# A change to a kernel

A Trainium2 kernel in raw Bass. Each change is traced through the code before it is run; then its result is given, and at the end why.

## The inputs

From the reference program:

~~~python
D_MODEL = 1024
BATCH = 1
SEQ = 512
DEPTH = 1
HEAD_DIM = 64
ATTN_HEADS = 8
ATTN_W = ATTN_HEADS * HEAD_DIM
CONV_W = 256
MEM_HEADS = 4
MEM_W = MEM_HEADS * HEAD_DIM
MIX_W = ATTN_W + CONV_W + MEM_W
N_MEM = 256
DILATED_PATTERNS = ((128, 1), (512, 4), (2048, 16))
ROPE_THETA = 500000.0
ROT_DIM = HEAD_DIM // 4
CONV_K = 31
FFN_CONV_K = 3
D_FF = 2816
IN_COLS = 3 * ATTN_W + 2 * CONV_W + MEM_W
SPLITS = (ATTN_W, 2 * ATTN_W, 3 * ATTN_W, 3 * ATTN_W + 2 * CONV_W)
NORM_EPS = 1e-6
NEG_INF = -1e30
DEPTH_2 = 2
FOX_HEADS = 8
NSA_HEADS = 8
NSA_KV_HEADS = 2
NSA_GROUP = NSA_HEADS // NSA_KV_HEADS
CMP_BLOCK = 32
CMP_STRIDE = 16
CMP_HIDDEN = 4 * HEAD_DIM
SEL_BLOCK = 64
SEL_TOPK = 16
WINDOW = 512
Q_BLOCK = 128
ROPE_DIM = HEAD_DIM // 4
D_FF_2 = 4 * D_MODEL
RMS_EPS = 1e-6
FORGET_BIAS_INIT = 3.0
FORCE_SCORE = 1e6
NEG_BIG = -1e30
FOX_W = FOX_HEADS * HEAD_DIM
NSA_W = NSA_HEADS * HEAD_DIM
KV_W = NSA_KV_HEADS * HEAD_DIM
D_IN = sum(SPLITS_2)
def setup_inputs(seed=0):
    out = dict(first_inputs(seed))
    for name, value in second_inputs(seed + 1).items():
        if name != "x":
            out[name + "_2"] = value
    return out
def setup_inputs(seed=0):
    import zlib
    import numpy as np
    out = dict(_drawn_inputs(seed))
    spreads = {}
    factors = {'mix_norm_g': 6.98,
     'mem_norm_g': 8.0,
     'q_norm_g': 8.0,
     'k_norm_g': 8.0,
     'mq_norm_g': 8.0,
     'mk_norm_g': 8.0,
     'conv_dw_b': 4.167,
     'conv_ln_g': 6.126,
     'conv_ln_b': 7.287,
     'ffn_norm_g': 3.717,
     'ffn_dw_b': 3.722,
     'norm_mix_2': 7.44,
     'b_forget_2': 5.378,
     'cmp_pos_2': 8.0,
     'cmp_b1_2': 8.0,
     'cmp_b2_2': 8.0,
     'norm_mlp_2': 3.831,
     'norm_final_2': 2.867}
    for name, (base, spread) in spreads.items():
        noise = np.random.default_rng([zlib.crc32(name.encode()), seed]).standard_normal(out[name].shape)
        drawn = base * np.exp(spread * noise) if base else spread * noise
        out[name] = __import__('jax').numpy.asarray(drawn.astype(out[name].dtype))
    for name, factor in factors.items():
        out[name] = (out[name] * factor).astype(out[name].dtype)
    return out
~~~

## The kernel

This version passes the check below. Parts that the changes do not touch are left out, as marked.

~~~python
import numpy as np
import concourse.bass as bass
from concourse import mybir
from contextlib import ExitStack
P = 128
S = 512
D = 1024
DC = D // P
HD = 64
NMEM = 256
CONV_K, CONV_W = 31, 256
HALO = CONV_K // 2
FF1, FF2 = 2816, 4096
LAYERS = 2
CMP_LEN, CMP_STEP = 32, 16
NCMP = (S - CMP_LEN) // CMP_STEP + 1
EPS = 1e-6
BIG = 1e30
TT = S // P
RING = 3
# ... lines 21 to 45 left out
def build(nc, xT, memT, positions, wstream, params, fconst, bconst, lncount, trig2, out):
# ... lines 47 to 50 left out
    with ctx:
        KIB = 1024
        base = 16512
        def at(name, shape, dtype, offset):
            return nc.alloc_sbuf_tensor_at(name, [P, *shape], dtype, offset=base + offset)
        def sem(name):
            return ctx.enter_context(nc.semaphore(name))
# ... lines 58 to 64 left out
        R = 84 * KIB
        T = R + 88 * KIB
# ... lines 67 to 69 left out
        qm = at("qm", [2, S], f32, R + 32 * KIB)
        km = at("km", [2, NMEM], f32, R + 36 * KIB)
# ... lines 72 to 84 left out
        cos1 = at("cos1", [S], f32, R + 79 * KIB)
        sin1 = at("sin1", [S], f32, R + 81 * KIB)
        mem_x = at("mem_x", [DC, NMEM], f32, R)
        mn_hi = at("mn_hi", [DC, NMEM], f32r, R + 51 * KIB)
        mn_lo = at("mn_lo", [DC, NMEM], f32r, R + 59 * KIB)
# ... lines 90 to 96 stand in the diff
        hid1_lo = at("hid1_lo", [22, S], f32r, R + 44 * KIB)
        qa = at("qa", [4, S], f32, R)
        ka = at("ka", [4, S], f32, R + 8 * KIB)
        va = at("va", [TT, 512], f32, R + 24 * KIB)
        qb = at("qb", [4, S], f32, R + 32 * KIB)
        ksw = at("ksw", [2, S], f32, R + 40 * KIB)
# ... lines 103 to 113 left out
        cprob = at("cprob", [8, 32], f32, R + 63 * KIB)
        cprobT = at("cprobT", [TT, 256], f32, R + 84 * KIB)
# ... lines 116 to 124 stand in the diff
        mx_hi, mx_lo = mx[:, :, 0, :], mx[:, :, 1, :]
        ya_hi = at("ya_hi", [4, S], f32r, R + 68 * KIB)
# ... lines 127 to 134 left out
        ri = at("ri", [S], f32, T + 6 * KIB)
        tmp = at("tmp", [3, S], f32, T + 8 * KIB)
        t1 = at("t1", [S], f32, T + 14 * KIB)
# ... lines 138 to 144 left out
        Q = T + 16 * KIB
# ... lines 146 to 151 left out
        neg_g = at("neg_g", [2], f32, Q)
# ... lines 153 to 158 left out
        ident, rot, headmean, mean1024, mean256 = (fc[:, i * P:(i + 1) * P] for i in range(5))
# ... lines 160 to 166 left out
        def pcol(name, i=0, n=1):
            a = PAR[name][0] + i
            return par[:, a:a + n]
        ps = [ctx.enter_context(nc.psum_tensor(f"bank{i}", [P, S], f32)) for i in range(8)]
        w_loaded = [sem(f"w_loaded{i}") for i in range(RING)]
        wake_set, zero_set, w_rounded, w_split, blocks_done = sem("wake_set"), sem("zero_set"), sem("w_rounded"), sem("w_split"), sem("blocks_done")
        x_loaded = [sem(f"x_loaded{n}") for n in range(4)]
        mem_loaded, par_loaded, mask_loaded, pos_loaded, lnc_loaded = (
            sem(n) for n in ("mem_loaded", "par_loaded", "mask_loaded", "pos_loaded", "lnc_loaded"))
        norm_sq, norm_sum, norm_rt, norm_hi, norm_lo = (
            sem(n) for n in ("norm_sq", "norm_sum", "norm_rt", "norm_hi", "norm_lo"))
# ... lines 178 to 191 stand in the diff
        scored, row_min, row_exp, row_sum, p_scaled, p_turned, p_kept, pv_done = (
            sem(n) for n in ("scored", "row_min", "row_exp", "row_sum", "p_scaled", "p_turned", "p_kept",
                             "pv_done"))
        conv_taps, ln_sum, ln_centred, ln_sq, ln_rt, ln_full, ln_hi, ln_lo = (
            sem(n) for n in ("conv_taps", "ln_sum", "ln_centred", "ln_sq", "ln_rt", "ln_full", "ln_hi", "ln_lo"))
        ln_ri, ln_row = sem("ln_ri"), sem("ln_row")
        o_hi, o_lo = sem("o_hi"), sem("o_lo")
# ... lines 199 to 201 left out
        fg_turned, fg_abs, fg_exp, fg_log, fg_cum, fg_parts = (
# ... lines 203 to 211 left out
        tiles, taken = [], {"act": 0, "dve": 0, "w1": 0}
# ... lines 213 to 216 left out
        def tile(kind, i, block, n, bank=None):
            who = TAKER[kind]
            taken[who] += 1
            tiles.append((kind, i, block, n, len(tiles) % 4 if bank is None else bank, who, taken[who]))
            return len(tiles) - 1
        IN1 = []
        for n, (kind, i) in enumerate(IN1_ORDER):
# ... lines 224 to 229 stand in the diff
        OUT1 = [tile("add", m, B_OUT1 + m, 1) for m in range(DC)]
        UP1 = [tile(("fg", "fu")[i % 2], i // 2, B_UP1 + i, 1) for i in range(44)]
        DN1 = [tile("add", m, B_DOWN1 + DOWN1_BLOCKS * m, DOWN1_BLOCKS) for m in range(DC)]
        HEAD2 = [("gate", 0), ("kz", 0), ("cmp", 0), ("kz", 1), ("cmp", 1), ("kz", 2), ("kz", 3)]
        TURN2 = [[("qr", i) for i in range(4)], [("kr", 0), ("kr", 1), ("v", 4), ("v", 5)],
                 [("v", i) for i in range(4)], [("cp", i) for i in range(4)]]
# ... lines 236 to 252 left out
                ph[f"down{half}"] = [tile("add", m, u + 16 + 2 * m, 2) for m in range(DC)]
            LIN.append(ph)
        def idx_of_rope(t):
            return tiles[t][1] + (4 if tiles[t][0] == "kr" else 0)
        def filled(t):
            return tiles[t][2] + tiles[t][3]
        def took(t):
            return {"act": act_took, "dve": dve_took, "w1": w1_took}[tiles[t][5]], tiles[t][6]
# ... lines 261 to 274 left out
        NORM_G = {0: "mix_g", 1: "mem_g", 2: "ffn_g", 3: "norm_mix0", 4: "norm_mlp0", 5: "norm_mix1",
# ... lines 276 to 288 left out
        def width(u):
            kind, _, t = units[u][:3]
# ... lines 291 to 302 left out
        def output(u):
            kind, h, t = units[u][:3]
            cols_ = slice(t * P, (t + 1) * P)
# ... lines 306 to 309 left out
        def group_output(u):
            _, h, t = units[u][:3]
            t2 = units[u + 2][2]
            both, row = ((ya_hi, ya_lo), h // 2) if units[u][0] == "fox" else ((yn_hi, yn_lo), h % 4)
# ... lines 314 to 330 left out
        def _(sp):
# ... lines 332 to 337 left out
            def load(slot, b, unsplit_before=False):
                if unsplit_before:
                    sp.wait_ge(blocks_done, b + (1 - RING))
                else:
                    sp.wait_ge(w_split, b + (1 - RING))
                sp.dma_start(w_raw[:, slot, :], wstream[b]).then_inc(w_loaded[slot], 16)
            for b in range(RING, SINES_AT):
                load(b % RING, b)
            sp.wait_ge(trig_packed, 1)
# ... lines 347 to 354 stand in the diff
                    load(b0 % RING, b0, unsplit_before=True)
                    b0 += 1
# ... lines 357 to 371 left out
        def _(pool):
# ... lines 373 to 394 left out
            def scale_gate(l):
                b = GATE_BLOCK[l]
                slot = b % RING
# ... lines 398 to 402 left out
                g_ = pcol(NORM_G[3 + 2 * l], 0, DC)
                nc.gpsimd.tensor_tensor(gate_weights(slot).rearrange("p (c n) -> p c n", n=32), w_, bass.AP(g_.tensor, g_.offset, [g_.ap[0], [1, DC], [0, 32]]),
                                        ALU.mult).then_inc(w_split, 1)
            for n, (b0, b1) in enumerate(RUNS):
# ... lines 407 to 412 left out
                if b1 < NBLOCKS:
                    with pool.Fori(0, 4) as turn:
                        for j in range(6):
                            slot, loads = (b1 + j) % RING, turn * 2 + ((b1 + j) // RING + 1)
# ... lines 417 to 424 left out
        def _(pe):
            last_on_bank = {}
            def linear(t, hi, lo, cols_, chunks, ready=None, first_chunk=0, last=True, base=0, part=None):
                kind, i, block_, n, bank, _, _ = tiles[t]
# ... lines 429 to 481 left out
            def linear_gate(t, n):
                _, _, block_, _, bank, _, _ = tiles[t]
# ... lines 484 to 497 left out
            def linear_w1(t, half):
                _, n, block_, _, bank, _, _ = tiles[t]
# ... lines 500 to 520 left out
            def norm_mean_half(n, part, cols_=S):
# ... lines 522 to 530 left out
                src = (sq if n != 1 else sqm)[:, last, :] if part else (acc if n != 1 else accm)[:, :]
# ... lines 532 to 548 left out
            def linear_pair(ta, tb, ready, n=None):
                for c in range(DC):
                    linear(ta, hn_hi, hn_lo, S, DC, ready, part=(c, c + 1))
                    linear(tb, hn_hi, hn_lo, S, DC, part=(c, c + 1))
                    if n is not None and c == 3:
                        norm_rows(n)
            def turn_tile(src, bank, n, rows=P):
                for t in range(n):
# ... lines 557 to 572 stand in the diff
                    _, h, t = units[u][:3]
                    w = width(u)
                    if u - u0 < 4:
                        pe.wait_ge(*freed[u - u0])
                    elif in_place(u - 4):
# ... lines 578 to 582 left out
                for u in range(i, i + n):
                    _, h, t = units[u][:3]
# ... lines 585 to 606 left out
            def values(j):
                kind, _, t = units[j][:3]
# ... lines 609 to 747 left out
            for i in range(len(IN1) + 2):
                if i < len(IN1):
                    t = IN1[i]
                    if tiles[t][0] in ("km", "vm"):
                        linear(t, mn_hi, mn_lo, NMEM, DC, (norm_lo, DC) if tiles[t][:2] == ("km", 0) else None)
# ... lines 753 to 776 left out
                if 0 <= i - 1 < len(IN1):
                    t = IN1[i - 1]
                    w = tokens(t)
                    if t in QK:
                        pe.wait_ge(qk_sq, QK[t] + 1)
                        if QK[t]:
                            pe.wait_ge(qk_ri, QK[t])
                        for c in range(w // P):
# ... lines 785 to 793 stand in the diff
                            pe.wait_ge(v_kept, TURNED[t])
                        else:
                            pe.wait_ge(norm_acc, 2 * (DC - 2))
                        turn_tile(vt1[:, TURNED[t] % 2, :], 6, w // P).then_inc(v_turned, 1)
                if 0 <= i - 2 < len(IN1) and IN1[i - 2] in QK:
                    t = IN1[i - 2]
# ... lines 800 to 811 left out
            for t in OUT1[0:2]:
                linear(t, mix_hi, mix_lo, S, DC, part=(4, DC))
# ... lines 814 to 816 left out
            for t in UP1[2:]:
# ... lines 818 to 824 stand in the diff
                on_bank = {tiles[t][4]: t for t in jobs}
# ... lines 826 to 839 stand in the diff
                        turn_tile(sq[:, v_done % 2, :], 6, TT).then_inc(v_turned, 1)
                        v_done += 1
                for i in range(len(jobs) + 2):
                    if i == 0:
                        pe.wait_ge(mask_loaded, 16)
                    if i < len(jobs) and tiles[jobs[i]][0] == "w1":
# ... lines 846 to 863 left out
                    elif i < len(jobs) - 1 and i > 2 and tiles[jobs[i - 1]][0] == "w1":
# ... lines 865 to 875 left out
                        if tiles[jobs[i - 2]][0] == "w1":
                            linear_w1(jobs[i - 2], 1)
                    if 0 <= i - 1 < len(jobs) and not (i < len(jobs) and tiles[jobs[i]][0] == "w1"):
# ... lines 879 to 888 left out
                    if i == 15:
                        pe.wait_ge(*took(ph["cmp"][1]))
                        for g in range(2):
                            for f in range(2):
                                mm = nc.tensor.matmul(ps[4][:, g * NCMP:(g + 1) * NCMP], pcol(f"w2_k{l}", f * P, P),
                                                      hidc[:, 0, f, g * NCMP:(g + 1) * NCMP], start=f == 0, stop=f == 1)
# ... lines 895 to 901 stand in the diff
                        pe.wait_ge(*took(ph["cmp"][3]))
                        pe.wait_ge(v_kept, v_done)
# ... lines 904 to 949 left out
        def _(act):
            A = nc.scalar.activation
# ... lines 952 to 1011 left out
            def exp_row(u):
                kind, w = units[u][0], width(u)
                act.wait_ge(row_min, u + 1)
                src = srow[:, u % 4, :] if kind == "b1" else s_bank(u)[:, 0:w]
                k = col_of(u)
                ins = A(exponentials(u), src, ACT.Exp, scale=-1.0, bias=cols[:, 0, k:k + 1], accum_out=cols[:, 1, k:k + 1])
                if kind not in GATED:
                    ins.then_inc(row_exp, 1)
                else:
                    ins.then_inc(row_sum, 1)
                    act.wait_ge(row_sum, sum(1 for v in units[:u + 1] if v[0] in GATED))
                    _, h, t = units[u][:3]
# ... lines 1024 to 1069 left out
            def compressed_exp(u0, t):
# ... lines 1071 to 1074 left out
                A(cprob[:, :, 0:NCMP], crow[:, 0:8 * NCMP].rearrange("p (h n) -> p h n", h=8), ACT.Exp,
                  scale=-1.0).then_inc(c_exp, 1)
# ... lines 1077 to 1082 stand in the diff
            norm_first_squares(0, x)
            act.wait_ge(mem_loaded, 16)
            norm_first(1, mem_x, mn_hi)
            norm_first_root(0)
# ... lines 1087 to 1093 stand in the diff
                        act.wait_ge(ln_centred, c + 1)
                        A(sqc[:, c, :], conv_acc[:, c, :], ACT.Square).then_inc(ln_sq, 1)
                    act.wait_ge(ln_sum, 2)
                    A(lnr[:, :], ps[3][:, 0:TT], ACT.Sqrt, bias=pcol("eps")).then_inc(ln_rt, 1)
                    exp_row(0)
                if i == len(IN1):
# ... lines 1100 to 1107 left out
                if i < len(IN1):
                    t = IN1[i]
                    kind, idx, _, _, bank = tiles[t][:5]
                    w = tokens(t)
                    if kind == "gg":
                        act.wait_ge(rs_applied, SCALED[t])
                        if idx:
                            act.wait_ge(*took(IN1[0]))
                        A(tmp[:, 2, :], ps[bank][:, :], ACT.Sigmoid).then_inc(act_took, 1)
                    elif t in QK:
                        e = QK[t]
                        act.wait_ge(blocks_done, filled(t))
# ... lines 1120 to 1136 stand in the diff
                        if TURNED[t] >= 2:
                            act.wait_ge(v_turned, TURNED[t] - 1)
                        A(vt1[:, TURNED[t] % 2, 0:w], ps[bank][:, 0:w], ACT.Copy).then_inc(act_took, 1)
                if 1 <= i:
                    t = IN1[i - 1]
                    kind, idx = tiles[t][:2]
                    w = tokens(t)
                    if t in QK:
# ... lines 1145 to 1150 stand in the diff
                        if e:
                            act.wait_ge(qk_row, e)
                        else:
                            act.wait_ge(*took(IN1[2]))
                        col = cols[:, 1, half]
                        A(tmp[:, 2, 0:w].rearrange("p (n d) -> p n d", d=HD),
                          bass.AP(col.tensor, col.offset, [col.ap[0], [1, n8], [0, HD]]), ACT.Copy).then_inc(qk_wide, 1)
                    if t in TURNED:
# ... lines 1159 to 1163 left out
                        for c in range(w // P):
                            d = v1[:, c, idx * P:(idx + 1) * P] if kind == "v" else vm[:, c, idx * P:(idx + 1) * P]
                            at_ = c if kind == "v" else TT + c
                            ins = A(d, ps[6][:, c * P:(c + 1) * P], ACT.Copy, scale=cols[:, 2, at_:at_ + 1])
# ... lines 1168 to 1175 left out
            for j in range(22 + 1):
                for k in range(2):
                    if j < 22:
# ... lines 1179 to 1183 left out
                        A(yrow[:, (2 * j + k) % 4, :], ps[tiles[t][4]][:, :], ACT.Identity, scale=pcol("ffn_w", 3 * ch + 1),
                          bias=pcol("ffn_b", ch)).then_inc(ff_lin, 1)
                    p_ = j - 1
                    if p_ >= 0 and k == 0:
                        act.wait_ge(*took(UP1[2 * p_]))
                        A(yrow[:, (2 * p_) % 4, :], yrow[:, (2 * p_) % 4, :], ACT.Silu).then_inc(ff_silu, 1)
# ... lines 1190 to 1196 stand in the diff
                act.dma_start(cs2[:, :, :], trig2).then_inc(trig2_loaded, 16)
                jobs = ph["in"]
                for i in range(len(jobs) + 1):
# ... lines 1200 to 1208 stand in the diff
                            A(ka[:, idx, :], src[:, :], ACT.Copy).then_inc(act_took, 1)
                        elif kind == "v":
                            vi = v_done + V_SEQ[idx]
                            act.wait_ge(v_turned, vi - 1)
                            A(sq[:, vi % 2, :], src[:, :], ACT.Copy).then_inc(act_took, 1)
# ... lines 1214 to 1223 stand in the diff
                            for g in range(2):
                                A(cmp_t[0:64, g, :], src[64 * g:64 * g + 64, :], ACT.Copy)
                                ins = A(cmp_t[64:128, g, 0:S - 1], src[64 * g:64 * g + 64, 1:S], ACT.Copy)
                            ins.then_inc(act_took, 1)
                    if i >= 1:
                        t = jobs[i - 1]
                        kind, idx = tiles[t][:2]
# ... lines 1231 to 1235 left out
                    if i >= 2 and tiles[jobs[i - 2]][0] == "w1" and tiles[jobs[i - 2]][1] % 2:
                        t = jobs[i - 2]
                        kv = tiles[t][1] // 2
                        act.wait_ge(blocks_done, filled(t))
                        A(w1sum[:, :], ps[7][:, kv * 256:(kv + 1) * 256], ACT.Copy).then_inc(w1_kept, 1)
                        act.wait_ge(w1_folded, 2 * l + kv + 1)
                        for f in range(2):
                            a_ = P + (2 * kv + f) * 2 * NCMP
                            A(hidc[:, kv, f, :], ps[4][:, a_:a_ + 2 * NCMP], ACT.Gelu_apprx_tanh,
                              bias=pcol(f"b1_{'kv'[kv]}{l}", f)).then_inc(w1_took, 1)
# ... lines 1246 to 1252 stand in the diff
                    act.wait_ge(mix_full, DC * l + m + 1)
                    A(mx_hi[:, m, :], tmp[:, m % 3, :], ACT.Copy, scale=0.5).then_inc(mix_rounded, 1)
                norm_ahead(4 + 2 * l, ph["out"])
                for half in range(2):
                    for i, t in enumerate(ph[f"up{half}"]):
                        n = 22 + 32 * l + 16 * half + i
                        act.wait_ge(*took(t))
# ... lines 1260 to 1271 left out
        def _(dve):
            V = nc.vector
            chain = [0]
            def link(ins):
                chain[0] += 1
                ins.then_inc(dve_chain, 1)
                dve.wait_ge(dve_chain, chain[0])
# ... lines 1279 to 1292 left out
            def scale(t):
                dve.wait_ge(blocks_done, filled(t))
                bank = ps[tiles[t][4]]
# ... lines 1296 to 1478 left out
            ang, turns, red = (angle[:, i, :] for i in range(3))
# ... lines 1480 to 1485 left out
            for c_ in (C1, C2, C3):
                link(V.scalar_tensor_tensor(out=ang, in0=turns, scalar=-c_, in1=ang, op0=ALU.mult, op1=ALU.add))
            link(V.tensor_scalar(turns, ang, np.pi / 2, None, ALU.add))
            link(V.tensor_scalar(red, turns, PI, -TWO_PI, ALU.is_gt, ALU.mult))
# ... lines 1490 to 1495 stand in the diff
            for i in range(len(IN1) + 2):
                if i == 4:
                    for c in range(1, DC - 1):
                        norm_add(1, c, NMEM)
                if i == 6:
                    dve.wait_ge(trig_ready, 128)
# ... lines 1502 to 1512 left out
                if i < len(IN1) and tiles[IN1[i]][0] == "gg":
# ... lines 1514 to 1518 left out
                    dve.wait_ge(*took(IN1[i]))
                    dve.wait_ge(rs_applied, SCALED[IN1[i]])
                    V.tensor_tensor(conv_in[:, c, HALO:HALO + S], ps[tiles[IN1[i - 1]][4]][:, :], tmp[:, 2, :],
                                    ALU.mult).then_inc(dve_took, 1)
                if 0 <= i - 1 < len(IN1) and IN1[i - 1] in QK:
# ... lines 1524 to 1538 stand in the diff
                    dve.wait_ge(qk_sum, e + 1)
                    if e >= 2:
                        dve.wait_ge(qk_wide, e - 1)
                    var, tall = ps[4][:, 16:16 + n8], ps[4][:, 32:32 + n8]
                    V.tensor_tensor(var.rearrange("p (t h) -> p t h", h=2), ps[4][:, 0:n8].rearrange("p (t h) -> p t h", h=2),
                                    bass.AP(extra.tensor, extra.offset, [extra.ap[0], [1, n8 // 2], [0, 2]]),
                                    ALU.add).then_inc(qk_var, 1)
# ... lines 1546 to 1551 left out
                    V.scalar_tensor_tensor(out=cols[:, 1, half], in0=tall, scalar=1.5, in1=cols[:, 1, half],
                                           op0=ALU.add, op1=ALU.mult).then_inc(qk_ri, 1)
                if 0 <= i - 2 < len(IN1) and IN1[i - 2] in QK:
                    t = IN1[i - 2]
                    kind, idx = tiles[t][:2]
# ... lines 1557 to 1577 stand in the diff
                V.tensor_tensor(mix_lo[:, 4 + c, :], lny[:, c, :], mix_hi[:, 4 + c, :].bitcast(f32),
                                ALU.subtract).then_inc(ln_lo, 1)
# ... lines 1580 to 1582 left out
            for j in range(22 + 1):
                for k in range(2):
# ... lines 1585 to 1592 left out
                    if p_ >= 0 and k == 1:
                        dve.wait_ge(ff_full, p_ + 1)
                        dve.wait_ge(ff_hi, p_ + 1)
                        V.tensor_tensor(hid1_lo[:, p_, :], tmp[:, p_ % 3, :], hid1_hi[:, p_, :].bitcast(f32),
                                        ALU.subtract).then_inc(ff_lo, 1)
                    if j < 22:
                        t = UP1[2 * j + k]
                        ch, y, src = j + 22 * k, yrow[:, (2 * j + k) % 4, :], ps[tiles[t][4]]
                        dve.wait_ge(ff_lin, 2 * j + k + 1)
                        link(V.scalar_tensor_tensor(out=y[:, 1:S], in0=src[:, 0:S - 1], scalar=pcol("ffn_w", 3 * ch),
                                                    in1=y[:, 1:S], op0=ALU.mult, op1=ALU.add))
# ... lines 1604 to 1646 stand in the diff
                        dve.wait_ge(cmp_out, 2 * l + 2)
                        a_ = PAR[f"b2_v{l}"][0]
                        for r in range(4):
                            ins = V.tensor_tensor(vbd[32 * r:32 * r + NCMP, :, r * HD:(r + 1) * HD],
                                                  ps[6][0:NCMP, 0:P].rearrange("p (g d) -> p g d", g=2),
                                                  par[0:NCMP, a_:a_ + P].rearrange("p (g d) -> p g d", g=2), ALU.add)
# ... lines 1653 to 1655 left out
                    if i < len(jobs) and tiles[jobs[i]][0] == "cp":
# ... lines 1657 to 1667 left out
                    if i < len(jobs) and tiles[jobs[i]][0] == "cmp":
                        kv = tiles[jobs[i]][1]
                        dve.wait_ge(*took(jobs[i]))
                        for g in range(2):
                            src = cmp_t[:, g, 0:1]
                            src = bass.AP(src.tensor, src.offset, [src.ap[0], [2, 16], [CMP_STEP, NCMP]])
# ... lines 1674 to 1676 left out
                            ins = V.tensor_tensor(d, src, pv, ALU.add)
# ... lines 1678 to 1701 left out
                    if i == 8:
# ... lines 1703 to 1705 left out
                        link(V.tensor_tensor(rt[0:8, :], cum, c3[0:8, :], ALU.subtract))
                        link(V.tensor_copy(mid_b[0:8, :], rt[0:8, :]))
                        V.tensor_copy(c3[32:40, :], mid_b[0:8, :])
# ... lines 1709 to 1715 stand in the diff
                        dve.wait_ge(cmp_rot, l + 1)
                        for g in range(2):
                            cs_ = [csc[:, n, 0:NCMP] for n in range(2)]
                            sl = slice(g * NCMP, (g + 1) * NCMP)
                            link(V.tensor_tensor(tmp[:, 0, sl], t1[:, sl], cs_[0], ALU.mult))
                            link(V.tensor_tensor(tmp[:, 1, sl], ps[5][:, sl], cs_[1], ALU.mult))
                            rows = slice(64 * g, 64 * g + 64)
                            ins = V.tensor_tensor(kc[rows, g, :], tmp[rows, 0, sl], tmp[rows, 1, sl], ALU.add)
# ... lines 1724 to 1771 left out
def _stream(i):
    w, kvm = i["w_in"][0], i["w_mem_kv"][0]
    glu = w[:, 1536:2048].reshape(D, 2, 2, P).transpose(0, 2, 1, 3).reshape(D, 512)
    at = {"ga": (glu, 0, 256), "gg": (glu, 128, 256), "q": (w, 0, P), "k": (w, 512, P), "v": (w, 1024, P),
          "qm": (w, 2048, P), "km": (kvm, 0, P), "vm": (kvm, 256, P)}
    out = []
    for kind, n in IN1_ORDER:
# ... lines 1779 to 1783 left out
    for l in range(LAYERS):
# ... lines 1785 to 1792 left out
        w1 = [a.reshape(4, 4, P, 256).transpose(0, 2, 1, 3).reshape(4, P, 1024) for a in i["cmp_w1_2"][l]]
        w1 = [w1[0][:2], w1[0][2:], w1[1][:2], w1[1][2:]]
# ... lines 1795 to 1799 left out
        out.append(np.stack([_blocks(ga), _blocks(gb)], axis=1).reshape(-1, P, 1024))
# ... lines 1801 to 1805 left out
    return np.ascontiguousarray(np.concatenate(out, axis=0))
# ... lines 1807 to 1810 left out
        at, w = PAR[name]
# ... lines 1812 to 1845 left out
def _inv_freq():
    f = np.float32
    return np.power(f(500000.0), -np.arange(0, 16, 2, dtype=f) / f(16)).astype(f)
def _constants():
    f = np.float32
    p = np.arange(P)
    rot = np.zeros((P, P), f)
# ... lines 1853 to 1859 stand in the diff
    valid0 = np.zeros((P, 32), f)
    valid0[:, :NCMP] = end[None, :] <= p[:, None]
    n = np.arange(64)
    both = ((p[:, None] % 64 == n[None, :]) & (n[None, :] < 2 * NCMP)).astype(f)
    parts = (p[:, None] % 32 == np.arange(32)[None, :]).astype(f)
# ... lines 1865 to 1872 left out
        for part in (0, 32, 64):
# ... lines 1874 to 1877 left out
    count = (gap <= 64).astype(int) + ((gap % 4 == 0) & (gap <= 256)) + ((gap % 16 == 0) & (gap <= 1024))
    lnc = np.where(count > 0, -np.log(np.maximum(count, 1)), BIG).astype(f)
    lnc = lnc.reshape(TT, P, S).transpose(1, 0, 2)
    inv = np.zeros((P, 1), f)
# ... lines 1882 to 1888 stand in the diff
    from concourse.bass_utils import run_bass_kernel_spmd
    i = {k: np.asarray(v) for k, v in inputs.items()}
    fconst, bconst, lnc, trig2 = _constants()
# ... lines 1892 to 1904 left out
~~~

## The check

Each version is built for the chip and then run in the instruction-level simulator with its race detector on. The run must end, and the outputs must be finite and agree with the reference within bounds. A version can fail by a data race, a semaphore race, a deadlock, NaN or inf, wrong values, a read of memory that it has not written, or a refusal by the build. The simulator fills memory that was never written with NaN and refuses most reads of bytes that still belong to an earlier tile. The race detector takes semaphore waits and drains, with what follows from them, as order. Queue order serves between TensorE's matmuls and transposes, except in the row-tile case below; on another engine it does not order a compute instruction's write after an earlier compute instruction's read, whatever the distance. It also counts as data races, when nothing orders them, two engines on one PSUM bank and 32-partition quadrant, reads included; two matmuls from different row tiles of one tiling mode into one bank and quadrant; and two Pool instructions in which different Q7 cores both read or both write the same 16 partitions, the cores being counted from each operand's start partition. A wait on an engine's compute instruction covers its earlier compute instructions. Most reads of SBUF or PSUM bytes last written under another tensor's name are refused, padding included.

## Change 1, to the kernel above

~~~diff
--- before.py
+++ after.py
@@ -90,7 +90,7 @@
         angle = at("angle", [3, 32], f32, R + 32 * KIB)
         pos_i = at("pos_i", [32], dt.int32, R + 33 * KIB)
         pos_f = at("pos_f", [32], f32, R + 34 * KIB)
-        trig = at("trig", [2, 32], f32, R + 35 * KIB)
+        trig = at("trig", [3, 32], f32, R + 35 * KIB)
         mix_hi = at("mix_hi", [DC, S], f32r, R)
         mix_lo = at("mix_lo", [DC, S], f32r, R + 16 * KIB)
         hid1_hi = at("hid1_hi", [22, S], f32r, R)
@@ -116,9 +116,8 @@
         cmp_t = at("cmp_t", [2, S], f32, R + 66 * KIB)
         cmp_g = at("cmp_g", [2, 16, 64], f32, R + 70 * KIB)
         w1sum = at("w1sum", [256], f32, R + 62 * KIB)
-        rope_hi = at("rope_hi", [2, S], f32r, R + 16 * KIB)
-        rope_lo = at("rope_lo", [2, S], f32r, R + 20 * KIB)
-        rot_r = at("rot_r", [P], f32r, R + 64 * KIB)
+        rope_v = at("rope_v", [2, S], f32, R + 16 * KIB)
+        rope_w = at("rope_w", [2, S], f32, R + 20 * KIB)
         cs2 = at("cs2", [2, S], f32, R + 82 * KIB)
         sg = at("sg", [2 * DC, S], f32, R)
         mx = at("mx", [DC, 2, S], f32r, R)
@@ -178,14 +177,13 @@
         par_early, fc_loaded, norm_cols = sem("par_early"), sem("fc_loaded"), sem("norm_cols")
         norm_acc, norm_ri, norm_row = sem("norm_acc"), sem("norm_ri"), sem("norm_row")
         csc_kept, trig_scaled = sem("csc_kept"), sem("trig_scaled")
-        rope_split, rot_rounded = sem("rope_split"), sem("rot_rounded")
+        rope_moved = [sem(f"rope_moved{i}") for i in range(2)]
         rs_kept, rs_applied, rope_in, gated = sem("rs_kept"), sem("rs_applied"), sem("rope_in"), sem("gated")
         act_took, dve_took, dve_chain, act_chain = (
             sem(n) for n in ("act_took", "dve_took", "dve_chain", "act_chain"))
-        qk_sq, qk_sum, qk_var, qk_rt, qk_ri, qk_wide, qk_row, qk_raw, qk_final, rope_sum = (
-            sem(n) for n in ("qk_sq", "qk_sum", "qk_var", "qk_rt", "qk_ri", "qk_wide", "qk_row", "qk_raw", "qk_final",
-                             "rope_sum"))
-        rotated, roped, v_turned, v_kept = sem("rotated"), sem("roped"), sem("v_turned"), sem("v_kept")
+        qk_sq, qk_sum, qk_var, qk_rt, qk_ri, qk_wide, qk_row, qk_raw, qk_final = (
+            sem(n) for n in ("qk_sq", "qk_sum", "qk_var", "qk_rt", "qk_ri", "qk_wide", "qk_row", "qk_raw", "qk_final"))
+        v_turned, v_kept = sem("v_turned"), sem("v_kept")
         trig_angle, trig_filled, trig_packed, trig_ready = (
             sem(n) for n in ("trig_angle", "trig_filled", "trig_packed", "trig_ready"))
         norm_gx, w1_took, w1_kept, w1_folded = sem("norm_gx"), sem("w1_took"), sem("w1_kept"), sem("w1_folded")
@@ -224,6 +222,8 @@
             IN1.append(tile(kind, i, B_IN1 + n, 1, n if n < 4 else (n - 4) % 3))
         QK = {t: e for e, t in enumerate(t for t in IN1 if tiles[t][0] in ("q", "k", "qm", "km"))}
         ROPE = {t: n for n, t in enumerate(t for t in IN1 if tiles[t][0] in ("q", "k"))}
+        RAW = {t: n for n, t in enumerate(t for t in IN1 if tiles[t][0] in ("qm", "km"))}
+        SWAPPED = ((0, 8), (8, 0), (64, 72), (72, 64))
         TURNED = {t: n for n, t in enumerate(t for t in IN1 if tiles[t][0] in ("v", "vm"))}
         def tokens(t):
             return NMEM if tiles[t][0] in ("km", "vm") else S
@@ -347,8 +347,9 @@
             sp.wait_ge(trig_filled, 2)
             for n, full in enumerate((sin1, cos1)):
                 for row in (0, 8, 64, 72):
+                    part = 2 if n == 0 and row in (8, 72) else n
                     sp.dma_start(full[row:row + 8, :].rearrange("f (a j) -> f a j", a=16),
-                                 trig[:, n, :]).then_inc(trig_ready, 16)
+                                 trig[:, part, :]).then_inc(trig_ready, 16)
             for n, (b0, b1) in enumerate(RUNS):
                 b0 = max(b0, SINES_AT)
                 if n:
@@ -557,16 +558,6 @@
                     mm = nc.tensor.transpose(ps[bank][:, t * rows:(t + 1) * rows], src[0:rows, t * P:(t + 1) * P],
                                              ident[0:rows, 0:rows])
                 return mm
-            def rotate(n, src, cols_=S):
-                if 0 < n <= len(ROPE):
-                    pe.wait_ge(rope_sum, n)
-                elif n:
-                    pe.wait_ge(roped, n - len(ROPE))
-                nc.tensor.matmul(ps[5][:, 0:cols_], rot, src, start=True, stop=True).then_inc(rotated, 1)
-            def rotate_split(n, slot):
-                pe.wait_ge(roped, n - len(ROPE))
-                nc.tensor.matmul(ps[5][:, :], rot_r[:, :], rope_hi[:, slot, :], start=True, stop=False)
-                nc.tensor.matmul(ps[5][:, :], rot_r[:, :], rope_lo[:, slot, :], start=False, stop=True).then_inc(rotated, 1)
             def scores(i, u0, freed, n=2):
                 kind = units[i][0]
                 for u in range(i, i + n):
@@ -785,9 +776,6 @@
                             mm = nc.tensor.matmul(ps[4][:, 2 * c:2 * c + 2], sq[:, QK[t] % 2, c * P:(c + 1) * P],
                                                   headmean[:, 0:P:HD], start=True, stop=True)
                         mm.then_inc(qk_sum, 1)
-                    if t in ROPE:
-                        pe.wait_ge(qk_raw, QK[t] + 1)
-                        rotate(ROPE[t], tmp[:, ROPE[t] % 2, :])
                     if t in TURNED:
                         pe.wait_ge(*took(t))
                         if TURNED[t]:
@@ -818,7 +806,7 @@
                 linear(t, hn_hi, hn_lo, S, DC)
             for n, t in enumerate(DN1):
                 linear(t, hid1_hi, hid1_lo, S, 22, (ff_lo, 0) if n == 0 else None)
-            roped_n, v_done = len(ROPE), len(TURNED)
+            v_done = len(TURNED)
             for l in range(LAYERS):
                 ph = LIN[l]
                 jobs = ph["in"]
@@ -826,14 +814,9 @@
                 spare = (w1_kept, 2 * l + 2)
                 first_free = [spare if b == 7 else took(on_bank[b]) for b in ((2, 7, 0, 1) if l == 0 else (0, 1, 2, 7))]
                 def finish(m):
-                    nonlocal roped_n, v_done
+                    nonlocal v_done
                     t = jobs[m]
                     kind = tiles[t][0]
-                    if kind in ("qr", "kr"):
-                        pe.wait_ge(rot_rounded, l + 1)
-                        pe.wait_ge(rope_split, 6 * l + idx_of_rope(t) + 1)
-                        rotate_split(roped_n, roped_n % 2)
-                        roped_n += 1
                     if kind == "v":
                         pe.wait_ge(*took(t))
                         pe.wait_ge(v_kept, v_done)
@@ -895,7 +878,6 @@
                         mm.then_inc(cmp_out, 1)
                     if i == 18:
                         pe.wait_ge(cmp_biased, l + 1)
-                        pe.wait_ge(roped, roped_n - len(ROPE))
                         nc.tensor.matmul(ps[5][:, 0:2 * NCMP], rot, t1[:, 0:2 * NCMP], start=True,
                                          stop=True).then_inc(cmp_rot, 1)
                     if i == 25:
@@ -1077,6 +1059,10 @@
             def compressed_keep(u0, t):
                 act.wait_ge(c_turned, TT * LIN_OF[u0] + t + 1)
                 A(cprobT[:, t, :], ps[3][:, 0:256], ACT.Copy).then_inc(c_kept, 1)
+            def move_rows(n, src):
+                act.wait_ge(rope_in, n + 1)
+                for to, at_ in SWAPPED:
+                    act.dma_start(rope_w[to:to + 8, n % 2, :], src[at_:at_ + 8, :]).then_inc(rope_moved[n % 2], 16)
             norm_first(0, x, hn_hi)
             act.dma_start(pos_i[:, :], positions).then_inc(pos_loaded, 16)
             act.dma_start(par[:, EARLY:], params[:, EARLY:]).then_inc(par_loaded, 16)
@@ -1087,7 +1073,8 @@
             act.wait_ge(norm_row, 1)
             A(rs[:, :], ps[7][:, :], ACT.Copy).then_inc(rs_kept, 1)
             act.wait_ge(trig_angle, 1)
-            A(trig[:, :, :], angle[:, 0:2, :], ACT.Sin).then_inc(trig_packed, 1)
+            A(trig[:, 0:2, :], angle[:, 0:2, :], ACT.Sin)
+            A(trig[:, 2, :], angle[:, 0, :], ACT.Sin, scale=-1.0).then_inc(trig_packed, 1)
             for i in range(len(IN1) + 1):
                 if i == len(IN1) - 1:
                     for c in range(2):
@@ -1120,17 +1107,12 @@
                         if e >= 2:
                             act.wait_ge(qk_sum, e - 1)
                         A(sq[:, e % 2, 0:w], ps[bank][:, 0:w], ACT.Square).then_inc(qk_sq, 1)
-                        if t in ROPE:
-                            if ROPE[t] >= 2:
-                                act.wait_ge(rotated, ROPE[t] - 1)
-                            A(tmp[:, ROPE[t] % 2, :], ps[bank][:, :], ACT.Identity,
-                              scale=neg_g[:, 0:1] if kind == "q" else pcol("k_g")).then_inc(qk_raw, 1)
-                        elif kind == "qm":
+                        if kind == "qm":
                             A(qm[:, idx, :], ps[bank][:, :], ACT.Identity, scale=neg_g[:, 1:2]).then_inc(qk_raw, 1)
-                        else:
+                        elif kind == "km":
                             A(km[:, idx, :], ps[bank][:, 0:w], ACT.Identity, scale=pcol("mk_g")).then_inc(qk_raw, 1)
-                        if t not in ROPE:
-                            act.wait_ge(qk_raw, e + 1)
+                        if t in RAW:
+                            act.wait_ge(qk_raw, RAW[t] + 1)
                             act.sem_inc(act_took, 1)
                     elif t in TURNED:
                         act.wait_ge(blocks_done, filled(t))
@@ -1145,6 +1127,8 @@
                         e, n8 = QK[t], 2 * w // P
                         q_like = kind in ("q", "qm")
                         half = slice(8 * (e % 2), 8 * (e % 2) + n8)
+                        if t in ROPE:
+                            move_rows(ROPE[t], tmp[:, ROPE[t] % 2, :])
                         act.wait_ge(qk_var, e + 1)
                         A(cols[:, 1, half], ps[4][:, 16:16 + n8], ACT.Sqrt, scale=64.0 if q_like else 1.0).then_inc(qk_rt, 1)
                         act.wait_ge(qk_ri, e + 1)
@@ -1190,7 +1174,7 @@
                     if p_ >= 0 and k == 1:
                         act.wait_ge(ff_full, p_ + 1)
                         A(hid1_hi[:, p_, :], tmp[:, p_ % 3, :], ACT.Copy).then_inc(ff_hi, 1)
-            roped_n, v_done = 8, 6
+            v_done = 6
             for l in range(LAYERS):
                 ph = LIN[l]
                 norm_ahead(3 + 2 * l, LIN[0]["down1"] if l else DN1)
@@ -1200,9 +1184,7 @@
                     if i < len(jobs):
                         t = jobs[i]
                         kind, idx, _, _, bank = tiles[t][:5]
-                        if kind in ("qr", "kr"):
-                            act.wait_ge(blocks_done, filled(t))
-                        elif kind not in ("cp", "w1"):
+                        if kind not in ("cp", "w1", "qr", "kr"):
                             act.wait_ge(rs_applied, SCALED[t])
                         src = ps[bank]
                         if kind == "kz":
@@ -1214,10 +1196,8 @@
                         elif kind == "gate":
                             A(fgs[:, :], src[:, :], ACT.Identity, bias=pcol(f"fgate_b{l}")).then_inc(act_took, 1)
                         elif kind in ("qr", "kr"):
-                            rn = roped_n + idx + (4 if kind == "kr" else 0)
-                            act.wait_ge(roped, max(rn - 1 - len(ROPE), 0))
-                            A(rope_hi[:, rn % 2, :], src[:, :], ACT.Copy,
-                              scale=-0.125 if kind == "qr" else 1.0).then_inc(rope_in, 1)
+                            n = len(ROPE) + 6 * l + idx_of_rope(t)
+                            move_rows(n, rope_v[:, n % 2, :])
                         elif kind == "cmp":
                             if idx:
                                 act.wait_ge(cmp_full, 2 * l + 1)
@@ -1246,7 +1226,6 @@
                     if i == 3:
                         act.wait_ge(fg_abs, l + 1)
                         A(z32[:, 2, :, :], z32[:, 1, :, :], ACT.Exp, scale=-1.0).then_inc(fg_exp, 1)
-                roped_n += 6
                 v_done += 6
                 attend(FIRST["fox", l], FIRST["nsa", l], ph["gates"])
                 for m in range(DC):
@@ -1490,6 +1469,7 @@
             link(V.tensor_tensor(turns, turns, red, ALU.add))
             link(V.tensor_scalar(turns, turns, PI, -PI, ALU.min, ALU.max))
             V.tensor_scalar(ang, ang, PI, -PI, ALU.min, ALU.max).then_inc(trig_angle, 1)
+            V.memset(rope_w[:, :, :], 0.0)
             V.memset(conv_in[:, :, 0:HALO], 0.0)
             V.memset(conv_in[:, :, HALO + S:], 0.0)
             dve.wait_ge(rs_kept, 1)
@@ -1524,15 +1504,12 @@
                     t = IN1[i - 1]
                     kind, idx, _, _, bank = tiles[t][:5]
                     if t in ROPE:
-                        n = ROPE[t]
-                        part = (t1, ri)[n % 2]
-                        dve.wait_ge(rotated, n + 1)
-                        V.scalar_tensor_tensor(out=part[:, :], in0=ps[bank][:, :],
-                                               scalar=neg_g[:, 0:1] if kind == "q" else pcol("k_g"), in1=cos1[:, :],
-                                               op0=ALU.mult, op1=ALU.mult).then_inc(dve_took, 1)
-                        link(V.tensor_tensor(ps[5][:, :], ps[5][:, :], sin1[:, :], ALU.mult))
-                        dve.wait_ge(*took(t))
-                        V.tensor_tensor(part[:, :], ps[5][:, :], part[:, :], ALU.add).then_inc(rope_sum, 1)
+                        g_ = neg_g[:, 0:1] if kind == "q" else pcol("k_g")
+                        dve.wait_ge(qk_sq, QK[t] + 1)
+                        V.scalar_tensor_tensor(out=tmp[:, ROPE[t] % 2, :], in0=ps[bank][:, :], scalar=g_, in1=sin1[:, :],
+                                               op0=ALU.mult, op1=ALU.mult).then_inc(rope_in, 1)
+                        link(V.scalar_tensor_tensor(out=ps[bank][:, :], in0=ps[bank][:, :], scalar=g_, in1=cos1[:, :],
+                                                    op0=ALU.mult, op1=ALU.mult))
                     e, n8 = QK[t], 2 * tokens(t) // P
                     half = slice(8 * (e % 2), 8 * (e % 2) + n8)
                     extra = cols[:, 3, TT:TT + 2] if kind == "km" else cols[:, 3, 0:TT]
@@ -1557,21 +1534,24 @@
                     e, w = QK[t], tokens(t)
                     dve.wait_ge(qk_row, e + 1)
                     if t in ROPE:
-                        n = ROPE[t]
-                        part = (t1, ri)[n % 2]
-                        dve.wait_ge(rope_sum, n + 1)
+                        part = (t1, ri)[ROPE[t] % 2]
+                        dve.wait_ge(*took(t))
                         if kind == "q":
                             V.tensor_tensor(q1[:, idx, :], ps[7][:, :], part[:, :], ALU.mult).then_inc(qk_final, 1)
                         else:
                             V.tensor_tensor(k1[:, idx, :], ps[7][:, :], part[:, :], ALU.mult).then_inc(qk_final, 1)
                     elif kind == "qm":
-                        dve.wait_ge(qk_raw, e + 1)
+                        dve.wait_ge(qk_raw, RAW[t] + 1)
                         V.tensor_tensor(qm[:, idx, :], ps[7][:, :], qm[:, idx, :], ALU.mult).then_inc(qk_final, 1)
                     else:
-                        dve.wait_ge(qk_raw, e + 1)
+                        dve.wait_ge(qk_raw, RAW[t] + 1)
                         V.tensor_tensor(km[:, idx, :], ps[7][:, 0:w], km[:, idx, :], ALU.mult).then_inc(qk_final, 1)
                 for _ in range(IN1_TAPS.get(i, 0)):
                     conv_tap()
+                if 0 <= i - 1 < len(IN1) and IN1[i - 1] in ROPE:
+                    n, bank = ROPE[IN1[i - 1]], tiles[IN1[i - 1]][4]
+                    dve.wait_ge(rope_moved[n % 2], 64 * (n // 2 + 1))
+                    V.tensor_tensor((t1, ri)[n % 2][:, :], ps[bank][:, :], rope_w[:, n % 2, :], ALU.add).then_inc(dve_took, 1)
             attend_first(len(U1))
             for c in range(2):
                 dve.wait_ge(ln_hi, c + 1)
@@ -1604,43 +1584,37 @@
                         V.scalar_tensor_tensor(out=y[:, 0:S - 1], in0=src[:, 1:S], scalar=pcol("ffn_w", 3 * ch + 2),
                                                in1=y[:, 0:S - 1], op0=ALU.mult, op1=ALU.add).then_inc(dve_took, 1)
             add_residual(DN1, 3)
-            roped_n = len(ROPE)
             for l in range(LAYERS):
                 ph = LIN[l]
                 dve.wait_ge(blocks_done, B_L + l * LAYER_BLOCKS)
                 V.memset(kc[:, :, :], 0.0)
                 V.memset(vbd[:, :, :], 0.0)
                 V.memset(cmp_g[:, :, :, 2 * NCMP:], 0.0)
-                V.tensor_copy(rot_r[:, :], rot).then_inc(rot_rounded, 1)
+                V.memset(rope_w[:, :, :], 0.0)
                 link(V.memset(c3[:, :], 0.0))
                 norm_factor(3 + 2 * l)
                 jobs = ph["in"]
                 dve.wait_ge(rs_kept, 3 + 2 * l)
                 for i in range(len(jobs) + 2):
-                    if 0 <= i - 2 < len(jobs) and tiles[jobs[i - 2]][0] in ("qr", "kr"):
-                        t = jobs[i - 2]
-                        kind, idx, _, _, bank = tiles[t][:5]
-                        dve.wait_ge(fg_parts, l + 1)
+                    if i < len(jobs) and tiles[jobs[i]][0] in ("qr", "kr"):
+                        kind, _, _, _, bank = tiles[jobs[i]][:5]
+                        n = len(ROPE) + 6 * l + idx_of_rope(jobs[i])
                         dve.wait_ge(trig_scaled, 2 * (l + 1))
-                        dve.wait_ge(roped, roped_n - len(ROPE))
-                        dve.wait_ge(rotated, roped_n + 1)
-                        V.scalar_tensor_tensor(out=t1[:, :], in0=ps[bank][:, :], scalar=-0.125 if kind == "qr" else 1.0,
-                                               in1=cs2[:, 0, :], op0=ALU.mult, op1=ALU.mult).then_inc(dve_took, 1)
-                        link(V.tensor_tensor(ps[5][:, :], ps[5][:, :], cs2[:, 1, :], ALU.mult))
-                        dve.wait_ge(*took(t))
-                        if kind == "qr":
-                            V.tensor_tensor(qb[:, idx, :], ps[5][:, :], t1[:, :], ALU.add).then_inc(roped, 1)
-                        else:
-                            V.tensor_tensor(ksw[:, idx, :], ps[5][:, :], t1[:, :], ALU.add).then_inc(roped, 1)
-                        roped_n += 1
-                    if i < len(jobs) and tiles[jobs[i]][0] in ("qr", "kr"):
-                        kind, idx, _, _, bank = tiles[jobs[i]][:5]
-                        n = 6 * l + idx_of_rope(jobs[i])
-                        dve.wait_ge(rope_in, n + 1)
-                        V.scalar_tensor_tensor(out=rope_lo[:, n % 2, :], in0=ps[bank][:, :],
-                                               scalar=-0.125 if kind == "qr" else 1.0,
-                                               in1=rope_hi[:, n % 2, :].bitcast(f32), op0=ALU.mult,
-                                               op1=ALU.subtract).then_inc(rope_split, 1)
+                        dve.wait_ge(blocks_done, filled(jobs[i]))
+                        for m, out_ in ((1, rope_v[:, n % 2, :]), (0, ps[bank][:, :])):
+                            ins = V.scalar_tensor_tensor(out=out_, in0=ps[bank][:, :],
+                                                         scalar=-0.125 if kind == "qr" else 1.0, in1=cs2[:, m, :],
+                                                         op0=ALU.mult, op1=ALU.mult)
+                            if m:
+                                ins.then_inc(rope_in, 1)
+                            else:
+                                link(ins)
+                    if 0 <= i - 1 < len(jobs) and tiles[jobs[i - 1]][0] in ("qr", "kr"):
+                        kind, idx, _, _, bank = tiles[jobs[i - 1]][:5]
+                        n = len(ROPE) + 6 * l + idx_of_rope(jobs[i - 1])
+                        dve.wait_ge(rope_moved[n % 2], 64 * (n // 2 + 1))
+                        V.tensor_tensor((qb if kind == "qr" else ksw)[:, idx, :], ps[bank][:, :], rope_w[:, n % 2, :],
+                                        ALU.add).then_inc(dve_took, 1)
                     if i < len(jobs) and jobs[i] in SCALED:
                         scale(jobs[i])
                     if i == 26:
@@ -1709,7 +1683,6 @@
                         link(V.tensor_tensor(t1[0:8, :], rt[0:8, :], mid_b[0:8, :], ALU.subtract))
                         V.tensor_copy(c3[64:72, :], t1[0:8, :]).then_inc(fg_parts, 1)
                     if i == 17:
-                        dve.wait_ge(roped, roped_n - len(ROPE))
                         dve.wait_ge(cmp_out, 2 * l + 1)
                         V.tensor_scalar(t1[:, 0:62], ps[4][:, 0:62], pcol(f"b2_k{l}"), None, ALU.add).then_inc(cmp_biased, 1)
                     if i == 19:
@@ -1853,7 +1826,7 @@
     for h in (0, 64):
         for d in range(8):
             rot[h + d + 8, h + d] = -1.0
-            rot[h + d, h + d + 8] = 1.0
+            rot[h + d, h + d + 8] = -1.0
     headmean = (p[:, None] // HD == p[None, :] // HD).astype(f) / HD
     tri = (np.arange(S)[None, :] >= p[:, None]).astype(f)
     end = np.arange(NCMP) * CMP_STEP + CMP_LEN - 1
@@ -1882,7 +1855,8 @@
     for h in (0, 64):
         inv[h:h + 8, 0] = inv[h + 8:h + 16, 0] = _inv_freq()
     ang = (i[None, :].astype(f) * inv).astype(f)
-    trig2 = np.stack([np.cos(ang), np.sin(ang)], axis=1).astype(f)
+    sign = np.where(p % 64 // 8 == 1, f(-1), f(1))
+    trig2 = np.stack([np.cos(ang), sign[:, None] * np.sin(ang)], axis=1).astype(f)
     return fconst, bconst, np.ascontiguousarray(lnc), np.ascontiguousarray(trig2)
 def kernel(**inputs):
     import concourse.bacc as bacc
~~~

### Trace

1. The diff in order.
- `trig` grows to [3, 32] at R+35 KiB. `rope_hi`/`rope_lo`/`rot_r` give way to f32 `rope_v` (R+16 KiB) and `rope_w` (R+20 KiB).
- Semaphores `rope_split`, `rot_rounded`, `rope_sum`, `rotated` and `roped` go, and `rope_moved[0..1]` come.
- `RAW` and `SWAPPED` are new. The SP sine DMAs choose part 2 for rows 8 and 72.
- PE loses `rotate`, `rotate_split` and their waits, plus the `roped` wait at i == 18.
- ACT gains `move_rows` and a second Sin. It loses the raw copies into `tmp` for q/k and the `rope_hi` copies. `qk_raw` is now counted by `RAW`.
- DVE gains two memsets of `rope_w`. Each rope tile now has two products, sine into `tmp` or `rope_v` and cosine in place in `ps[bank]`, then an add after the DMA.
- The constants `rot` and `trig2` change sign.

2. Signs. `SWAPPED` sends product rows 8..15 to rows 0..7 of `rope_w`, and rows 0..7 to 8..15. In `trig2`, `sign` is -1 where `p % 64 // 8 == 1`, which is rows 8..15 and 72..79. Row 0 receives -sin·x[8] and row 8 receives +sin·x[0], which is the rotation. In block one, `ACT.Sin, scale=-1.0` fills part 2, and rows 8 and 72 take it, so the result is the same. For compressed keys, `rot` now gives -x[0] at row 8. If `csc` comes from `cs2`, its sine there is negative too, and the product is +sin·x[0]. The fill of `csc` is left out. The signs close.

3. Space and names. `trig` takes 3·32·4 = 384 bytes from R+35 KiB and ends below `km` at R+36 KiB. `rope_w` takes 4096 bytes, R+20 to R+24 KiB, the range that `rope_lo` had. The placements of `q1`, `k1` and `v1` are left out, so whether one of them shares those bytes in block one cannot be tested. Rows of `rope_w` that no DMA fills come from `V.memset(rope_w[:, :, :], 0.0)`, under the right name. The eight sine and cosine DMAs still give 8·16 = 128.

4. DMA counts. Each tile posts four increments of 16 on `rope_moved[n % 2]`. For n = 0 the wait is 64, for n = 2 it is 128, and for n = 7 it is 64·4 = 256 on slot 1. In the layers n = 8 + 6l + idx: n = 8 waits for 64·5 = 320 and n = 19 for 64·10 = 640. Could DMAs of tile n+2 fill the count of tile n? They wait for `rope_in >= n + 3`, whose producer follows the DVE wait for tile n. The Trainium skill's DMA page warns of exactly such sharing; here the full count is waited for before the next use of the slot, so it closes.

5. Is the reuse of `tmp`, `rope_v` and `rope_w` ordered? The sine product of n+2 overwrites what the DMA of n read, after DVE waited for `rope_moved`. The DMA of n+2 overwrites `rope_w` rows that the add of n read; ACT waits for `rope_in`, and a wait on that DVE instruction covers the earlier add. Both close.

6. Progress. In block one at trip i, ACT squares `IN1[i]`, then `move_rows` waits for `rope_in` of `IN1[i - 1]`. DVE issues that after `qk_sq` of the same tile, already issued by ACT one trip earlier. The final add needs only those DMAs. For the first tile, DVE needs `qk_sq >= 1`, then ACT needs `rope_in >= 1`, then DVE needs 64: no cycle. In the layers, ACT at qr trip i waits for DVE's product of trip i, which needs `blocks_done` and `trig_scaled`. No cycle is visible.

7. `RAW` counts: each qm or km tile increments `qk_raw` once, and both ACT and DVE wait for `RAW[t] + 1`. These agree with the removal of the q/k increments.

8. PSUM across engines. In block one ACT's Square reads `ps[bank]` and increments `qk_sq`; DVE waits `QK[t] + 1` before touching the bank. In the layers ACT no longer reads the qr/kr bank, and DVE waits for `blocks_done`. The last bank access is the add that increments `dve_took`, which is the semaphore the old code used for these tiles. Cross-engine use closes.

9. The two products on one engine. Block one, n = 0, bank b:
`V.scalar_tensor_tensor(out=tmp[:, ROPE[t] % 2, :], in0=ps[bank][:, :], ...).then_inc(rope_in, 1)`
followed directly by
`link(V.scalar_tensor_tensor(out=ps[bank][:, :], in0=ps[bank][:, :], ...))`.
The first reads 512 columns of bank b, and the second writes those same 512 columns. What orders the write after the read? DVE waits on nothing between them. `link` increments `dve_chain` and waits after its own instruction is issued, so it orders the cosine product before later work, not after the sine product. The increment of `rope_in` is waited for by ACT only. DVE's wait on `rope_moved`, which follows from `rope_in`, comes later, before the add.

10. Could DVE queue order serve? The check says that outside TensorE it does not order a write after an earlier read, at any distance. The Trainium skill's VectorE page describes the DRAIN as a start-to-start gap and not a visibility fence, so it supplies no semaphore or explicit drain here. The old layer loop waited on its own `roped` before rewriting `t1`, which the preceding add had read. The new pair has no such wait.

11. The layers have the same shape. In `for m, out_ in ((1, rope_v[...]), (0, ps[bank][:, :]))`, m = 1 reads `ps[bank]` and increments `rope_in`; m = 0 immediately writes `ps[bank]`. With l = 0 and idx = 0 (n = 8), and again up to n = 19, no wait lies between them. All 20 rope tiles carry the pair.

12. Remaining place: at i == 17 `t1[:, 0:62]` is written after the `roped` wait was removed. Earlier reads of `t1` include the copy into `c3[64:72]` at i == 8. The cosine products' `link` waits, if a rope job falls in between, would cover it; the job order is left out. This is minor beside step 9.

13. Weighing. Rotation signs, DMA counts and progress hold on the printed lines. The placement of `rope_w` in block one is unseen and yields no finding. The unordered write of `ps[bank]` after the sine product's read is certain on every schedule and is met at the first q or k tile of block one. The forecast is a data race reported between those two VectorE instructions.

Verdict before the run: it fails with a data race (chance of passing: 10 in 100).

### Result

The version passed the check. It also gave the right result on a Trainium2 chip.

## Why change 1 passed

A near version failed with a data race:

~~~text
PsumBankConflict: PSUM bank conflict (core 0): DVE READ(bank1) and the earlier Activation READ(bank1) both use PSUM bank 1, partitions 0-31, and nothing orders them: the earlier instruction is Activation instruction #70 and engine DVE is only synchronized with Activation instructions through #67.
Prior Instruction I-12677 : ACT Activation wait:S[qk_sum]>=1 out=[dt.float32@sq_120_set:[[1024, 128], [1, 512]]] in=[dt.float32@bank1_set:[[512, 128], [1, 512]], 0, 1, 0] func=ActivationFunctionType.Square  update:S[qk_sq]++1
[cut]
~~~

From that version to this one (the hunks that bear on the fault; 4 others are left out):

~~~diff
--- before.py
+++ after.py
@@ -1506,8 +1506,7 @@
                     if t in ROPE:
                         g_ = neg_g[:, 0:1] if kind == "q" else pcol("k_g")
-                        dve.wait_ge(blocks_done, filled(t))
+                        dve.wait_ge(qk_sq, QK[t] + 1)
                         V.scalar_tensor_tensor(out=tmp[:, ROPE[t] % 2, :], in0=ps[bank][:, :], scalar=g_, in1=sin1[:, :],
                                                op0=ALU.mult, op1=ALU.mult).then_inc(rope_in, 1)
-                        dve.wait_ge(qk_sq, QK[t] + 1)
                         link(V.scalar_tensor_tensor(out=ps[bank][:, :], in0=ps[bank][:, :], scalar=g_, in1=cos1[:, :],
                                                     op0=ALU.mult, op1=ALU.mult))
~~~

The nearest break is two engines on one PSUM bank. ACT's Square of a q or k tile reads `ps[bank]` and increments `qk_sq`. DVE's sine product reads the same bank. The line `dve.wait_ge(qk_sq, QK[t] + 1)` stands before both DVE products, so both follow the Square.

In the near version that wait stood between the products, and the first had only `dve.wait_ge(blocks_done, filled(t))`. Its message names a DVE read of bank1 against an ACT read by a Square with `wait:S[qk_sum]>=1`. That wait is `e - 1`, so e = 2. DVE was synchronized only through ACT instruction 67, and the Square is 70. The DVE instruction's text is cut, but in the printed lines only the sine product reads the bank ahead of the wait on that Square. Reads alone suffice, by the check's bank rule and the Trainium skill's PSUM page.

The separate pair on one engine, sine product reading `ps[bank]` and cosine product rewriting it in place, has no wait between and was accepted in all 20 rope tiles. No message explains this. Likely the detector does not count this form, whose second instruction reads the same elements it writes in the same order. The chip gave the right result.

The trace in hindsight. Steps 10 and 13 went wrong. The access facts of steps 9 and 11 stand: `in0=ps[bank][:, :]` is read, then rewritten with no DVE wait between. The false part was forecasting a reported race from the check's broad sentence, which the result contradicts for this pair.

Step 10 used the VectorE page one-sidedly. Its measured same-engine failures are reads after writes, and it shows no lost earlier read. It also says an instruction that is not held starts earlier, so it gives no guarantee either way. What the printed code did show is that the cosine product uses one identical full-bank pattern for input and output, so it cannot write an element before reading it itself, after the earlier product has started on the same queue. That was never weighed.

Step 8 correctly closed the near version's fault with `qk_sq`, but did not name it as the riskiest access. Step 12's concern about `t1` was left open; the passing version holds those lines and was not flagged.

To carry over. When a VectorE product is to read a PSUM bank after ScalarE's read of it, check that the wait on ScalarE's read stands before that VectorE read, not only before the write. Two VectorE instructions that read a bank, the second rewriting it in place with the same pattern, were accepted here, which supports nothing wider.
